# A change to a kernel

A Trainium2 kernel in raw Bass. Each change is traced through the code before it is run; then its result is given, and at the end why.

## The inputs

From the reference program:

~~~python
D_MODEL = 2048
BATCH = 1
SEQ = 256
DEPTH = 1
MEM_LEN = 256
EPS = 1e-6
NEG_INF = -1e30
ROPE_THETA = 500000.0
Q_BLOCK = 128
DA_HEADS = 8
DA_DK = 64
DA_DV = 2 * DA_DK
NSA_HEADS = 16
NSA_GROUPS = 4
NSA_HPG = NSA_HEADS // NSA_GROUPS
NSA_DK = 64
CMP_LEN = 32
CMP_STRIDE = 16
CMP_HIDDEN = 128
SEL_LEN = 64
SEL_TOPK = 16
WINDOW = 512
FORCE_BONUS = 100.0
ROPE_DIM = DA_DK // 4
X_HEADS = 4
X_DH = 128
PEER_HEADS = 8
PEER_NKEYS = 128
PEER_EXPERTS = PEER_NKEYS * PEER_NKEYS
PEER_DQ = 256
PEER_TOPK = 16
PEER_CHUNK = 128
SPLIT_SIZES = (DA_HEADS * 2 * DA_DK, DA_HEADS * 2 * DA_DK, DA_HEADS * DA_DV,
               NSA_HEADS * NSA_DK, 6 * NSA_GROUPS * NSA_DK, NSA_HEADS * 3, 2 * D_MODEL)
IN_COLS = sum(SPLIT_SIZES)
SPLIT_POINTS = [int(o) for o in np.cumsum(SPLIT_SIZES)[:-1]]
kernel_name = 'hybrid_diffattn_nsa_peer_block'
~~~

The reference program's inputs, by name, type and shape:

~~~text
x: float32 [1, 256, 2048]
mem: float32 [1, 256, 2048]
positions: int32 [1, 256]
norm_mix_g: float32 [1, 2048]
w_in: float32 [1, 2048, 9776]
da_lambda_q1: float32 [1, 64]
da_lambda_k1: float32 [1, 64]
da_lambda_q2: float32 [1, 64]
da_lambda_k2: float32 [1, 64]
da_subln_g: float32 [1, 128]
nsa_cmp_pos: float32 [1, 32, 64]
nsa_cmpk_w1: float32 [1, 2048, 128]
nsa_cmpk_w2: float32 [1, 128, 64]
nsa_cmpv_w1: float32 [1, 2048, 128]
nsa_cmpv_w2: float32 [1, 128, 64]
w_branch_da: float32 [1, 1024, 2048]
w_branch_nsa: float32 [1, 1024, 2048]
w_out: float32 [1, 2048, 2048]
norm_x_g: float32 [1, 2048]
norm_mem_g: float32 [1, 2048]
w_xq: float32 [1, 2048, 512]
w_xkv: float32 [1, 2048, 1024]
w_xo: float32 [1, 512, 2048]
norm_ffn_g: float32 [1, 2048]
peer_wq: float32 [1, 2048, 2048]
peer_keys1: float32 [1, 128, 128]
peer_keys2: float32 [1, 128, 128]
peer_u: float32 [1, 16384, 2048]
peer_v: float32 [1, 16384, 2048]
norm_final_g: float32 [2048]
~~~

## The kernel

This version passes the check below. Parts that the changes do not touch are left out, as marked.

~~~python
import math
from contextlib import ExitStack
import numpy as np
import concourse.bass as bass
from concourse import mybir
F32 = mybir.dt.float32
U32 = mybir.dt.uint32
I32 = mybir.dt.int32
F32R = mybir.dt.float32r
ALU = mybir.AluOpType
ACT = mybir.ActivationFunctionType
AX = mybir.AxisListType
P = 128
D = 2048
S = 256
C = S // P
KT = D // P
NW = 512
PIECES = 8
# ... lines 20 to 25 stand in the diff
N_H, N_G, N_DK = 16, 4, 64
ZQ, ZK, ZV, NQ, NKV = 0, 1024, 2048, 3072, 4096
QKV_COLS = NKV + 6 * N_G * N_DK
NG_COLS = N_H * 3
BG = QKV_COLS + NG_COLS
K_CMP, V_CMP, K_SEL, V_SEL, K_WIN, V_WIN = (NKV + 256 * n for n in range(6))
ATT_SCALE = DA_DK ** -0.5
# ... lines 33 to 41 left out
T_KV, T_QKV, T_NG, T_BG, T_BR, T_WO, T_XQ, T_XO, T_PQ = 0, 2, 13, 14, 22, 26, 30, 31, 32
N_TILES = 36
N_QKV, N_BG, N_BR, N_WO, N_PQ = 11, 8, 4, 4, 4
# ... lines 45 to 47 left out
G_OT, G_MIX, G_X2, G_QX, G_OX, G_X3, G_PQ = 64, 72, 80, 88, 90, 92, 100
# ... lines 49 to 53 left out
RES_KB = 157
# ... lines 55 to 60 left out
class Chain:
    def __init__(self, eng, sem):
        self.eng, self.sem, self.n, self.var, self.per = eng, sem, 0, None, 0
    def __call__(self, ins):
        self.n += 1
        ins.then_inc(self.sem, 1)
        self.eng.wait_ge(self.sem, self.n if self.var is None else self.var * self.per + self.n)
    def loop(self, var, per):
        self.var, self.per, self.first = var, per, self.n
    def end(self, trips):
        assert self.n - self.first == self.per, (self.n - self.first, self.per)
        self.n += self.per * (trips - 1)
        self.var = None
def block_program(nc, x, mem, positions, norm_mix_g, w_in, lq1, lk1, lq2, lk2, subln_g, cmp_pos, ck1, ck2,
# ... lines 75 to 77 left out
    with ctx:
        def sb(name, shape, dt=F32):
            return ctx.enter_context(nc.sbuf_tensor(name, shape, dt))
        def sem(name):
# ... lines 82 to 90 left out
        xr = at_kb("xr", 48, [P, 2, KT, S], F32R)
# ... lines 92 to 94 left out
        orr = at_kb("orr", RES_KB, [P, 2, KT, S], F32R)
# ... lines 96 to 105 left out
        stage_a = big[:, 1024:2048].rearrange("p (c n) -> p c n", c=C)
# ... lines 107 to 131 left out
        oxr = xr[:, :, 0:X_H, :]
# ... lines 133 to 136 left out
        vmem = sb("vmem", [P, C, NW])
# ... lines 138 to 148 left out
        vc = sb("vc", [N_CMP, N_G * N_DK])
        lamb = sb("lamb", [P, 8])
        subg = sb("subg", [P, DA_DV])
        pos_i = sb("pos_i", [P, C], I32)
        rope = sb("rope", [P, 6, C, ROPE_HALF])
        inv = sb("inv", [P, ROPE_HALF])
        ssq = sb("ssq", [P, 12])
# ... lines 156 to 162 stand in the diff
        rec = sb("rec", [P, 8])
        coef = sb("coef", [P, 4])
        tmp3 = sb("tmp3", [P, 3 * N_DK])
        cs = sb("cs", [P, C, 2, N_CMP])
        cmx = sb("cmx", [P, 4])
        csum = sb("csum", [P, 4])
        vmem_flat = vmem[:, :, :].rearrange("p c n -> p (c n)")
# ... lines 170 to 193 left out
        psum = ctx.enter_context(nc.psum_tensor("banks", [P, 8 * NW], F32))
        B = [psum[:, n * NW:(n + 1) * NW] for n in range(8)]
        vacc = psum[:, 4 * NW:8 * NW]
        mem_landed = [sem(f"mem_landed{c}") for c in range(C)]
        x_landed, small_landed, w1_landed, gmem_landed, gmix_landed, gx_landed, h_landed = map(sem, (
            "x_landed", "small_landed", "w1_landed", "gmem_landed", "gmix_landed", "gx_landed", "h_landed"))
        grow_landed, gfin_landed, out_landed = map(sem, ("grow_landed", "gfin_landed", "out_landed"))
        w_landed = [sem(f"w_landed{r}") for r in range(WR)]
        w_hi, w_split, w_used = sem("w_hi"), sem("w_split"), sem("w_used")
        hi_done = sem("hi_done")
        acc0_ready = sem("acc0_ready")
        nacc0_ready = sem("nacc0_ready")
        acc_free = [sem(f"acc_free{c}") for c in range(C)]
        nacc_free = [sem(f"nacc_free{c}") for c in range(C)]
        tp_ready = [sem(f"tp_ready{b}") for b in range(2)]
        tp_free = [sem(f"tp_free{b}") for b in range(2)]
        consts_ready, sq_done, ms_done, rstd_done, xn_done = map(sem, ("consts_ready", "sq_done", "ms_done", "rstd_done", "xn_done"))
        dve_steps, act_steps, pool_steps = map(sem, ("dve_steps", "act_steps", "pool_steps"))
        angle_ready, sin_done, ng_ready, gn_tanh, gn_done, rope_done = map(sem, ("angle_ready", "sin_done", "ng_ready", "gn_tanh", "gn_done", "rope_done"))
        lam_in, lam_exp = sem("lam_in"), sem("lam_exp")
        blk_ready, hid_ready, hid_done, cmp_ready, cmp_done = map(sem, ("blk_ready", "hid_ready", "hid_done", "cmp_ready", "cmp_done"))
        staged, sc_ready, sc_free, nm_ready, exp_done = map(sem, ("staged", "sc_ready", "sc_free", "nm_ready", "exp_done"))
# ... lines 216 to 222 stand in the diff
        v_landed = [sem(f"v_landed{r}") for r in range(RING)]
        dot_done, v_used, route_scores, route_exp, gelu_done, ga_ready, diag_ready, vacc_free, y_done = map(
            sem, ("dot_done", "v_used", "route_scores", "route_exp", "gelu_done", "ga_ready", "diag_ready", "vacc_free", "y_done"))
        x_v = x[0].rearrange("(c p) d -> p c d", p=P)
        mem_v = mem[0].rearrange("(c p) d -> p c d", p=P)
        out_v = out[0].rearrange("(c p) d -> p c d", p=P)
        N_SMALL = 12
        def pieces_of(m):
            return m.rearrange("(s k p) n -> s p k n", k=KS, p=P)
        block = ctx.enter_context(nc.Block())
        @block.sync
        def _(sp):
            for c in range(C):
                sp.dma_start(mn[:, c, :], mem_v[:, c, :]).then_inc(mem_landed[c], 16)
            sp.dma_start(gmem, norm_mem_g[0].partition_broadcast(P)).then_inc(gmem_landed, 16)
            def load(n, tile, src, cols=NW):
                sp.wait_ge(w_split, tile * PIECES + (n + 1))
                sp.dma_start(wraw[:, n % WR, :, 0:cols], src).then_inc(w_landed[n % WR], 16)
            kv, wi = pieces_of(w_xkv[0]), pieces_of(w_in[0])
            for t in range(2):
                for n in range(PIECES):
                    load(n, T_KV + t, kv[n][:, :, t * NW:(t + 1) * NW])
                    if t == 0 and n == WR - 1:
                        sp.dma_start(xn, x_v).then_inc(x_landed, 16)
                        sp.dma_start(gmix, norm_mix_g[0].partition_broadcast(P)).then_inc(gmix_landed, 16)
            with sp.Fori(0, N_QKV) as i:
                for n in range(PIECES):
                    load(n, i + T_QKV, wi[n][:, :, bass.ds(i * NW, NW)])
            for n in range(PIECES):
                load(n, T_NG, wi[n][:, :, QKV_COLS:BG], NG_COLS)
            for b in range(2):
                sp.wait_ge(tp_ready[b], (G_CMP - 2 + b) // 2 + 1)
            for t, m in enumerate((ck1, cv1)):
                sp.dma_start(w1[:, t, :, :], m[0].rearrange("(l d) h -> d l h", d=64)).then_inc(w1_landed, 16)
            with sp.Fori(0, N_BG) as i:
                for n in range(PIECES):
                    load(n, i + T_BG, wi[n][:, :, bass.ds(i * NW + BG, NW)])
            br = (pieces_of(w_bda[0]), pieces_of(w_bnsa[0]))
            with sp.Fori(0, N_BR) as i:
# ... lines 262 to 270 stand in the diff
                sp.wait_ge(tp_ready[b], (G_X2 - 2 + b) // 2 + 1)
            sp.dma_start(gx, norm_x_g[0].partition_broadcast(P)).then_inc(gx_landed, 16)
            sp.dma_start(grow, norm_ffn_g[0].partition_broadcast(P)).then_inc(grow_landed, 16)
            xq, xo = pieces_of(w_xq[0]), pieces_of(w_xo[0])
            for n in range(PIECES):
                load(n, T_XQ, xq[n])
            for n in range(PIECES):
                load(n, T_XO, xo[n % 2][:, :, n // 2 * NW:(n // 2 + 1) * NW])
            pq = pieces_of(peer_wq[0])
            with sp.Fori(0, N_PQ) as i:
                for n in range(PIECES):
                    load(n, i + T_PQ, pq[n][:, :, bass.ds(i * NW, NW)])
            sp.wait_ge(w_split, N_TILES * PIECES + WR)
            sp.dma_start(gfin[:, :], norm_final_g.partition_broadcast(P)).then_inc(gfin_landed, 16)
            for c in range(C):
                sp.wait_ge(y_done, c + 1)
                sp.dma_start(out_v[:, c, :], xn3[:, c, :]).then_inc(out_landed, 16)
            sp.wait_ge(out_landed, 16 * C)
        @block.gpsimd
        def _(pool):
            link = Chain(pool, pool_steps)
            link(nc.gpsimd.memset(ident[:, :], 0.0))
            nc.gpsimd.affine_select(out=ident[:, :], in_=ident[:, :], compare_op=ALU.not_equal, fill=1.0, base=0,
                                    pattern=[[-1, P]], channel_multiplier=1).then_inc(consts_ready, 1)
            nc.gpsimd.memset(nhalf[:, :], -0.5).then_inc(consts_ready, 1)
            link(nc.gpsimd.memset(causal[:, :], 0.0))
            nc.gpsimd.affine_select(out=causal[:, :], in_=causal[:, :], compare_op=ALU.is_ge, fill=NEG, base=P,
# ... lines 298 to 300 left out
            for m, fill in ((cm_add, NEG), (cm_mul, 0.0)):
                nc.gpsimd.affine_select(out=m[:, :, :], in_=m[:, :, :], compare_op=ALU.is_ge, fill=fill,
# ... lines 303 to 306 left out
            def rsqrt(n, cols=C):
                pool.wait_ge(ms_done, n + 1)
                nc.gpsimd.tensor_tensor(rstd[:, 2 * n:2 * n + cols], msq[:, 2 * n:2 * n + cols], nhalf[:, 0:cols],
                                        ALU.pow).then_inc(rstd_done, 1)
# ... lines 311 to 315 left out
            with pool.Fori(0, N_G) as g:
                for j in range(2):
                    last_q = (11, 14)[j]
                    pool.wait_ge(tp_ready[0], g * 5 + last_q - (1 if j else 0))
                    pool.sem_inc(pool_turns, 1)
                    nc.gpsimd.tensor_copy(dqk[:, :, 0, :], z[:, :, bass.ds(g * 256 + (ZQ + 128 * j), 128)])
                    nc.gpsimd.tensor_copy(dqk[:, :, 1, :], z[:, :, bass.ds(g * 256 + (ZK + 128 * j), 128)]).then_inc(staged, 1)
                    pool.wait_ge(tp_ready[1], g * 5 + last_q - (1 if j else 0))
                    pool.sem_inc(pool_turns, 1)
                    nc.gpsimd.tensor_copy(nqs[:, :, :], z[:, :, bass.ds(g * 256 + (NQ + 128 * j), 128)]).then_inc(staged, 1)
# ... lines 326 to 333 stand in the diff
                if has_v:
                    if not (isinstance(u, int) and u == 1):
                        pool.wait_ge(v_used, u * 16 + (RING - 32))
                        pool.sem_inc(pool_turns, 1)
                    nc.gpsimd.tensor_copy(idx_v[1 - par][:, :], idx_u[1 - par][:, :]).then_inc(idx_v_ready, 1)
                    pool.wait_ge(idx_v_ready, u)
                    pool.sem_inc(pool_turns, 1)
# ... lines 341 to 343 left out
                for j in range(PK):
                    r = j % RING
                    if has_u:
                        pool.wait_ge(dot_done, u * 16 + (j + 1))
                        pool.sem_inc(pool_turns, 1)
                        nc.gpsimd.indirect_dma_start(u_ring[:, r, :], None, peer_u[0],
                                                     bass.IndirectOffsetOnAxis(ap=idx_u[par][:, j:j + 1], axis=0)).then_inc(u_landed[r], 16)
                    if has_v:
                        pool.wait_ge(v_used, u * 16 + (j + 1 - 16))
                        pool.sem_inc(pool_turns, 1)
                        nc.gpsimd.indirect_dma_start(v_ring[:, r, :], None, peer_v[0],
                                                     bass.IndirectOffsetOnAxis(ap=idx_v[1 - par][:, j:j + 1], axis=0)).then_inc(v_landed[r], 16)
            step(0, True, False, 0)
            pool.wait_ge(w_used, N_TILES * PIECES + WR)
            step(1, True, True, 1)
            with pool.Fori(0, PH - 1) as i:
                step(0, True, True, i * 2 + 2)
                step(1, True, True, i * 2 + 3)
            step(0, False, True, UNITS)
# ... lines 363 to 365 left out
        def _(pe):
# ... lines 367 to 372 left out
            def evacuated(n, g=None):
                if g is None:
                    pe.wait_ge(tp_free[n % 2], n // 2 + 2)
                else:
                    pe.wait_ge(tp_free[n % 2], g * (ATT_GROUPS // 2) + (G_ATT // 2 + n // 2 + 2))
            def transposes(n, tiles, g=None):
                bank = tp_begin(n, g)
                pe.sem_inc(pe_turns, 1)
                for src, col in tiles:
                    p, m = src.shape
                    last = nc.tensor.transpose(bank[0:m, col:col + p], src, ident[0:p, 0:p])
                last.then_inc(tp_ready[n % 2], 1)
            def part(tile, acc, n, lhs, bank=0, first=0, final=PIECES - 1, cols=NW):
                pe.wait_ge(w_split, tile * PIECES + (n + 1 + WR))
                for c in range(C):
                    if n == first:
                        pe.wait_ge((acc_free if bank == 0 else nacc_free)[c], acc + 1)
                    for k in range(KS):
                        hi, lo = (lhs[:, t, (n - first) * KS + k, c * P:(c + 1) * P] for t in range(2))
                        w_h, w_l = (ws[:, n % WR, t, k, 0:cols] for t in range(2))
                        dst = B[bank + c][:, 0:cols]
                        nc.tensor.matmul(dst, hi, w_h, start=(n == first and k == 0), stop=False)
                        nc.tensor.matmul(dst, hi, w_l, start=False, stop=False)
                        last = nc.tensor.matmul(dst, lo, w_h, start=False, stop=(n == final and k == KS - 1))
                    if c == C - 1:
                        last.then_inc(w_used, 1)
                    elif n == final:
                        last.then_inc(acc0_ready if bank == 0 else nacc0_ready, 1)
# ... lines 401 to 460 left out
            def values(U, products):
                pe.wait_ge(at_ready, U + 2)
                pe.wait_ge(ev_done, U + 1)
# ... lines 464 to 468 left out
            with pe.Fori(0, N_G) as g:
                for j in range(2):
                    T1, T2, CS, TC = ((0, 1, 4, 5), (6, 7, 8, 9))[j]
                    step = g * 2 + j
                    U = [g * 12 + (6 * j + u) for u in range(6)]
                    def fill(n):
                        part(step + T_BG, step + T_BG, n, xr)
                    def S_(u):
                        c = u % 2
                        nk = (c + 1) * P
                        if u < 2:
                            score(U[u], u, c, [(dT[64 * m:64 * m + 64, 0, c * P:(c + 1) * P], dT[64 * m:64 * m + 64, 1, 0:nk]) for m in range(2)],
                                  step * 2 + (c + 1))
                        else:
                            score(U[u], u, c, [(nqT[:, u // 2 - 1, c * P:(c + 1) * P], kT[:, m, 0:nk]) for m in range(2)])
                    def TP(u):
                        c = u % 2
                        if u < 2:
                            probs_T(U[u], u, c + 1, da_ready, step * 2 + (c + 1))
                        else:
                            probs_T(U[u], u, 2 * (c + 1), exp_done, U[u] + 1 + LAG)
                    def PV(u):
                        c = u % 2
                        a = at[0][:, u % 2, :]
                        kcs = range(c + 1)
                        if u < 2:
                            values(U[u], [(B[7][:, 0:P], [(a[:, kc * P:(kc + 1) * P], z[:, kc, bass.ds(g * 256 + (ZV + 128 * j), 128)]) for kc in kcs])])
                        else:
                            if u == 2:
                                evacuated(TC, g)
                            values(U[u], [
                                (B[7][:, 0:64], [(pcT[:, u // 2 - 1, c * P:(c + 1) * P], vc[:, bass.ds(g * 64, 64)])]),
                                (B[7][:, 64:128], [(a[:, kc * P:(kc + 1) * P], z[:, kc, bass.ds(g * 64 + V_SEL, 64)]) for kc in kcs]),
                                (B[7][:, 128:192], [(a[:, (c + 1 + kc) * P:(c + 2 + kc) * P], z[:, kc, bass.ds(g * 64 + V_WIN, 64)]) for kc in kcs])])
# ... lines 503 to 510 left out
                    fill(0)
                    evacuated(T1, g)
                    S_(0), S_(1)
                    evacuated(T2, g)
                    if j == 0:
                        evacuated(2, g)
                        evacuated(3, g)
                    bank = tp_begin(CS, g)
                    pe.sem_inc(pe_turns, 1)
                    for c in range(C):
                        for t in range(2):
                            last = nc.tensor.matmul(bank[:, (2 * c + t) * N_CMP:(2 * c + t + 1) * N_CMP],
# ... lines 523 to 542 stand in the diff
                c, hf = n // 2, n % 2
# ... lines 544 to 569 stand in the diff
                evacuated(G_X2 + n)
            whole(T_XQ, xr)
            pe.wait_ge(act_steps, 6)
            for c in range(C):
                transposes(G_QX + c, [(stage_b[:, c, t * P:(t + 1) * P], t * P) for t in range(X_H)])
            for c in range(C):
                evacuated(G_QX + c)
                pe.wait_ge(nacc_free[c], 1 + N_BR)
# ... lines 578 to 588 left out
            for c in range(C):
                pe.wait_ge(ev_done, 48 + 2 * c + 2 + 1)
                transposes(G_OX + c, [(ox[:, c, t * P:(t + 1) * P], t * P) for t in range(X_H)])
            for c in range(C):
                evacuated(G_OX + c)
            for n in range(PIECES):
                part(T_XO, T_XO + n // 2, n, oxr, first=n // 2 * 2, final=n // 2 * 2 + 1)
            norm_groups(G_X3, xn3, 3)
            for n in range(8):
                evacuated(G_X3 + n)
            with pe.Fori(0, N_PQ) as i:
                whole(i + T_PQ, xr, i + A_PQ)
# ... lines 601 to 628 left out
        def _(act):
# ... lines 630 to 633 left out
            act.sem_inc(w_split, WR)
            act.sem_inc(w_used, WR)
# ... lines 636 to 646 left out
            def squares(n, c, src, junk):
# ... lines 648 to 650 left out
                A(junk, src, ACT.Square, accum_out=ssq[:, 2 * n + c:2 * n + c + 1]).then_inc(sq_done, 1)
            def hi(n, tile, cols=NW):
                q = n + AHEAD
                act.wait_ge(w_landed[q % WR], tile * (16 * PIECES // WR) + 16 * (q // WR + 1))
                act.wait_ge(w_used, tile * PIECES + (q + 1))
                A(ws[:, q % WR, 0, :, 0:cols], wraw[:, q % WR, :, 0:cols], ACT.Copy).then_inc(w_hi, 1)
# ... lines 657 to 677 left out
            def evac_acc(c, tile, acc, dst, signal):
                if c == 0:
                    act.wait_ge(acc0_ready, acc + 1)
                else:
                    act.wait_ge(w_used, tile * PIECES + (PIECES + WR))
# ... lines 683 to 729 left out
            def exps(U, u, nk, x=0):
                act.wait_ge(nm_ready, U + 1)
                act.wait_ge(pt_ready, U + 1)
                for m in range(2):
                    last = A(Pr[x][:, u % 2, m * nk:(m + 1) * nk], Sc[x][:, u % 2, m * nk:(m + 1) * nk], ACT.Exp,
                             bias=nmx[:, u % 2, m:m + 1], accum_out=sums[:, u, 1 + m:2 + m])
# ... lines 736 to 740 left out
            with act.Fori(0, N_G) as g:
                for j in range(2):
                    T1, T2, CS, TC = ((0, 1, 4, 5), (6, 7, 8, 9))[j]
                    step = g * 2 + j
# ... lines 745 to 753 left out
                    tile = step + T_BG
                    exps(U[0], 0, nks[0])
                    exps(U[1], 1, nks[1])
                    hi(0, tile)
                    act.wait_ge(cm_ready, step + 1)
                    A(cs[:, :, :, :].rearrange("p c t n -> p (c t n)"), cs[:, :, :, :].rearrange("p c t n -> p (c t n)"), ACT.Exp).then_inc(cexp_done, 1)
                    hi(1, tile)
                    copy_pt(U[0], 0, nt[0])
                    exps(U[2], 2, nks[2])
                    hi(2, tile)
                    copy_pt(U[1], 1, nt[1])
                    exps(U[3], 3, nks[3])
                    hi(3, tile)
# ... lines 767 to 769 left out
                    hi(4, tile)
                    copy_pt(U[3], 3, nt[3])
                    exps(U[5], 5, nks[5])
                    hi(5, tile)
                    copy_pt(U[4], 4, nt[4])
                    hi(6, tile)
                    copy_pt(U[5], 5, nt[5])
                    hi(7, tile)
                    for c in range(C):
                        evac_acc(c, step + T_BG, step + T_BG, None, None)
                        A(gates[:, c, bass.ds(g * 1024 + 512 * j, NW)], B[c], ACT.Tanh, scale=0.5).then_inc(acc_free[c], 1)
# ... lines 781 to 793 stand in the diff
            for c in range(C):
                squares(2, c, h[:, c, :], square_b)
            for c in range(C):
                for q in range(4):
                    evac_hi(G_X2 + 4 * c + q, H_X2 + 4 * c + q, xr[:, 0, 4 * q:4 * q + 4, c * P:(c + 1) * P])
            for n in range(PIECES):
                hi(n, T_XQ)
# ... lines 801 to 814 left out
            for n in range(PIECES):
                hi(n, T_XO)
            act.wait_ge(h_done, 2 * N_WO + 2 * X_H)
            for c in range(C):
                squares(3, c, h[:, c, :], square_b)
            for c in range(C):
                for q in range(4):
                    evac_hi(G_X3 + 4 * c + q, H_X3 + 4 * c + q, xr[:, 0, 4 * q:4 * q + 4, c * P:(c + 1) * P])
            def query_tile(i, pieces=PIECES):
                for n in range(pieces):
                    hi(n, i + T_PQ)
                for c in range(C):
                    if c == 0:
                        act.wait_ge(acc0_ready, i + (A_PQ + 1))
                    else:
                        act.wait_ge(w_used, i * PIECES + ((T_PQ + 1) * PIECES + WR))
# ... lines 831 to 836 left out
                for hh in range(2):
                    act.wait_ge(tp_ready[hh], i * 2 + (G_PQ // 2 + 2))
                    A(scores[:, bass.ds(i * 1024 + 512 * hh, 512)] if not isinstance(i, int) else scores[:, i * 1024 + 512 * hh:i * 1024 + 512 * hh + 512],
                      B[2 + hh], ACT.Copy).then_inc(tp_free[hh], 1)
            def route_softmax(u):
                act.wait_ge(route_scores, u + 1)
                A(ex[:, :], sc16[:, :], ACT.Exp, bias=nsc[:, :], accum_out=exs[:, 0:1]).then_inc(route_exp, 1)
# ... lines 844 to 875 left out
        def _(dve):
# ... lines 877 to 882 left out
            dve.sem_inc(ev_done, 1)
# ... lines 884 to 891 left out
            def mean_squares(n, cols=2, count=None):
                dve.wait_ge(sq_done, count)
                V.tensor_scalar(msq[:, 2 * n:2 * n + cols], ssq[:, 2 * n:2 * n + cols], 1.0 / D, EPS, ALU.mult, ALU.add).then_inc(ms_done, 1)
            def scale_rows(n, src, dst, gain):
                dve.wait_ge(rstd_done, n + 1)
                for c in range(C):
                    V.scalar_tensor_tensor(out=dst[:, c, :], in0=src[:, c, :], scalar=rstd[:, 2 * n + c:2 * n + c + 1], in1=gain,
                                           op0=ALU.mult, op1=ALU.mult).then_inc(xn_done, 1)
            def lo(n, tile, cols=NW):
                q = n + AHEAD
                dve.wait_ge(w_hi, tile * PIECES + (q + 1))
                V.tensor_tensor(ws[:, q % WR, 1, :, 0:cols], wraw[:, q % WR, :, 0:cols], ws[:, q % WR, 0, :, 0:cols].bitcast(F32),
                                ALU.subtract).then_inc(w_split, 1)
# ... lines 905 to 939 left out
            V.tensor_scalar(rope[:, 3, :, :], rope[:, 1, :, :], math.pi / 2, None, ALU.add).then_inc(angle_ready, 1)
            link(V.tensor_tensor(lamp[:, 0:64], lam4[:, 0, :], lam4[:, 1, :], ALU.mult))
            link(V.tensor_tensor(lamp[:, 64:128], lam4[:, 2, :], lam4[:, 3, :], ALU.mult))
            V.reduce_sum(lamb[:, 0:2], lamp.rearrange("p (t d) -> p t d", t=2), axis=AX.X).then_inc(lam_in, 1)
# ... lines 944 to 963 left out
            for tiles, parts in ((4, [(ZQ, 32)]), (8, [(NQ, 16)]), (11, [(K_CMP, 4), (K_SEL, 4), (K_WIN, 4)])):
# ... lines 965 to 976 left out
                for c in range(C):
                    for first, n in parts:
                        rotate(c, first, n)
# ... lines 980 to 983 left out
            V.tensor_scalar(gn[:, :, :], gn[:, :, :], 0.5, 0.5, ALU.mult, ALU.add).then_inc(gn_done, 1)
            dve.wait_ge(lam_exp, 1)
            link(V.tensor_tensor(lamb[:, 4:5], lamb[:, 3:4], lamb[:, 2:3], ALU.subtract))
            link(V.tensor_scalar(lamb[:, 5:6], lamb[:, 4:5], -LAMBDA_INIT, None, ALU.add))
            neg_lam = lamb[:, 5:6]
            for t in range(2):
                for c in range(C):
                    dve.wait_ge(tp_free[c], (G_CMP + 2 * t + c) // 2 + 2)
                for lh in range(2):
                    last = V.tensor_tensor(blk[:, t, 16 * lh:16 * lh + 16, :, :],
                                           xsT[:, t, :, 16 * lh:16 * lh + 240].rearrange("p g (n l) -> p l g n", l=16),
                                           posT[:, 16 * lh:16 * lh + 16].unsqueeze(2).unsqueeze(3).broadcast_to([64, 16, N_G, N_CMP]), ALU.add)
                last.then_inc(blk_ready, 1)
            def softmax_in(U, u, nk, mask, x=0):
# ... lines 998 to 1002 left out
                if mask is None:
                    V.tensor_scalar(sv, pv, X_SCALE, None, ALU.mult).then_inc(sc_free, 1)
                else:
                    V.scalar_tensor_tensor(out=sv, in0=pv, scalar=ATT_SCALE, in1=mask.unsqueeze(1).broadcast_to([P, 2, nk]),
                                           op0=ALU.mult, op1=ALU.add).then_inc(sc_free, 1)
                dve.wait_ge(sc_free, U + 1 + LAG)
                link(V.reduce_max(mx[:, b, :], sv, axis=AX.X))
                V.tensor_scalar(nmx[:, b, :], mx[:, b, :], -1.0, None, ALU.mult).then_inc(nm_ready, 1)
            with dve.Fori(0, N_G) as g:
                link.loop(g, ATT_STEPS)
                for j in range(2):
                    CS, TC = ((4, 5), (8, 9))[j]
                    step = g * 2 + j
                    U = [g * 12 + (6 * j + u) for u in range(6)]
                    def SM(u):
                        c = u % 2
                        softmax_in(U[u], u, (c + 1) * P, causal[:, P:2 * P] if c == 0 else causal[:, :])
                    def difference(u):
                        dve.wait_ge(exp_done, U[u] + 1 + LAG)
                        nk = (u + 1) * P
                        p0, p1 = Pr[0][:, u, 0:nk], Pr[0][:, u, nk:2 * nk]
                        link(V.reciprocal(rec[:, 0:2], sums[:, u, 1:3]))
                        V.tensor_scalar(coef[:, 0:1], rec[:, 1:2], neg_lam, None, ALU.mult)
                        link(V.tensor_scalar(p0, p0, rec[:, 0:1], None, ALU.mult))
                        V.scalar_tensor_tensor(out=p0, in0=p1, scalar=coef[:, 0:1], in1=p0, op0=ALU.mult, op1=ALU.add).then_inc(da_ready, 1)
                    def EV(u):
# ... lines 1029 to 1035 stand in the diff
                        link(V.reciprocal(rec[:, 2:5], sums[:, u, 0:3]))
                        link(V.tensor_tensor(coef[:, 1:4], rec[:, 2:5], gn[:, c, bass.ds(g * 12 + (6 * j + 3 * t), 3)], ALU.mult))
                        tv = tmp3[:, :].rearrange("p (b d) -> p b d", b=3)
                        link(V.tensor_tensor(tv, B[7][:, 0:3 * N_DK].rearrange("p (b d) -> p b d", b=3),
# ... lines 1040 to 1045 stand in the diff
                        for c in range(C):
                            last = V.scalar_tensor_tensor(out=cs[:, c, :, :], in0=B[2 + CS % 2][:, 30 * c:30 * c + 30].rearrange("p (t n) -> p t n", t=2),
                                                          scalar=ATT_SCALE, in1=cm_add[:, c, :].unsqueeze(1).broadcast_to([P, 2, N_CMP]),
                                                          op0=ALU.mult, op1=ALU.add)
                        last.then_inc(tp_free[CS % 2], 1)
                        dve.wait_ge(tp_free[CS % 2], g * 5 + (G_ATT // 2 + CS // 2 + 2))
                        flat = cs[:, :, :, :].rearrange("p c t n -> p (c t) n")
                        link(V.reduce_max(cmx[:, :], flat, axis=AX.X))
                        V.tensor_tensor(flat, flat, cmx[:, :].unsqueeze(2).broadcast_to([P, 4, N_CMP]), ALU.subtract).then_inc(cm_ready, 1)
                    def compressed_out():
                        dve.wait_ge(cexp_done, step + 1)
                        flat = cs[:, :, :, :].rearrange("p c t n -> p (c t) n")
                        link(V.reduce_sum(csum[:, :], flat, axis=AX.X))
                        for c in range(C):
                            last = V.tensor_tensor(cs[:, c, :, :], cs[:, c, :, :], cm_mul[:, c, :].unsqueeze(1).broadcast_to([P, 2, N_CMP]), ALU.mult)
                        last.then_inc(cp_ready, 1)
# ... lines 1062 to 1086 stand in the diff
                        dve.wait_ge(acc0_ready, i + (T_BR + 1))
                    else:
                        dve.wait_ge(w_used, i * PIECES + (T_BR * PIECES + 4 + WR))
                    dve.wait_ge(tp_ready[c], i + G_MIX // 2)
                    V.scalar_tensor_tensor(out=stage_a[:, c, :], in0=gates[:, c, bass.ds(i * NW, NW)], scalar=1.0, in1=B[c],
                                           op0=ALU.add, op1=ALU.mult).then_inc(acc_free[c], 1)
                    lo(4 + c, i + T_BR)
                for n in range(6, PIECES):
                    lo(n, i + T_BR)
                for c in range(C):
                    if c == 0:
                        dve.wait_ge(nacc0_ready, i + 1)
                    else:
                        dve.wait_ge(w_used, i * PIECES + ((T_BR + 1) * PIECES + WR))
                        dve.wait_ge(mix_ready, i * 2 + 1)
                    V.scalar_tensor_tensor(out=half_mix, in0=gates[:, c, bass.ds(i * NW + D, NW)], scalar=1.0, in1=B[4 + c],
                                           op0=ALU.add, op1=ALU.mult).then_inc(nacc_free[c], 1)
# ... lines 1104 to 1117 stand in the diff
                    else:
                        dve.wait_ge(w_used, i * PIECES + ((T_WO + 1) * PIECES + WR))
                    hv = h[:, c, bass.ds(i * NW, NW)]
# ... lines 1121 to 1126 stand in the diff
            norm_lo(G_X2, H_X2, xr)
            for n in range(PIECES):
                lo(n, T_XQ)
            def XEV(v):
                c, hp = v // 2, v % 2
                dve.wait_ge(pv_ready, 48 + v + 1 + LAG)
                link(V.reciprocal(rec[:, 0:2], sums[:, v, 1:3]))
                V.tensor_tensor(ox[:, c, 256 * hp:256 * hp + 256].rearrange("p (m d) -> p m d", m=2), B[7][:, 0:256].rearrange("p (m d) -> p m d", m=2),
                                rec[:, 0:2].unsqueeze(2).broadcast_to([P, 2, P]), ALU.mult).then_inc(ev_done, 1)
# ... lines 1136 to 1142 left out
            for n in range(X_H):
                lo(2 * n, T_XO)
                lo(2 * n + 1, T_XO)
                for c in range(C):
                    if c == 0:
                        dve.wait_ge(acc0_ready, T_XO + n + 1)
                    else:
                        dve.wait_ge(w_used, T_XO * PIECES + 2 * n + 2 + WR)
                    hv = h[:, c, n * NW:(n + 1) * NW]
                    V.tensor_tensor(hv, B[c], hv, ALU.add).then_inc(acc_free[c], 1)
                    dve.wait_ge(acc_free[c], T_XO + n + 2)
                    dve.sem_inc(h_done, 1)
# ... lines 1155 to 1157 left out
            norm_lo(G_X3, H_X3, xr)
            for n in range(PIECES):
                lo(n, T_PQ)
# ... lines 1161 to 1170 left out
            def route(u, src, par):
# ... lines 1172 to 1175 left out
                link(V.tensor_tensor(cand[:, :, :], top[:, 0, :].unsqueeze(2).broadcast_to([P, PK, PK]),
# ... lines 1177 to 1180 left out
                V.tensor_scalar(nsc[:, :], sc16[:, 0:1], -1.0, None, ALU.mult).then_inc(route_scores, 1)
# ... lines 1182 to 1195 left out
                V.scalar_tensor_tensor(out=idx_u[par][:, :], in0=e12[:, 0, :], scalar=float(NKEYS), in1=e12[:, 1, :],
                                       op0=ALU.mult, op1=ALU.add).then_inc(idx_ready, 1)
# ... lines 1198 to 1201 left out
            def dot(u, par, j):
# ... lines 1203 to 1205 left out
                V.scalar_tensor_tensor(out=product, in0=u_ring[:, r, :], scalar=1.0, in1=xn3[:, par, :], op0=ALU.mult, op1=ALU.mult,
                                       accum_out=dots[:, par, j:j + 1]).then_inc(dot_done, 1)
            def weigh(u, par):
                dve.wait_ge(gelu_done, u + 1)
                V.tensor_tensor(ga[:, par, :], act_u[:, :], gw[:, par, :], ALU.mult).then_inc(ga_ready, 1)
            def add_out(u, par):
                dve.wait_ge(v_used, u * 16 + (16 + RING))
                V.tensor_tensor(h[:, par, :], vacc, h[:, par, :], ALU.add).then_inc(vacc_free, 1)
# ... lines 1214 to 1229 left out
            def step(u, par, add, route_next):
# ... lines 1231 to 1265 left out
            for c in range(C):
# ... lines 1267 to 1270 left out
                V.scalar_tensor_tensor(out=xn3[:, c, :], in0=h[:, c, :], scalar=rstd[:, 2 * n:2 * n + 1], in1=gfin[:, :],
                                       op0=ALU.mult, op1=ALU.mult).then_inc(y_done, 1)
# ... lines 1273 to 1291 left out
~~~

## The check

Each version is built for the chip and then run in the instruction-level simulator with its race detector on. The run must end, and the outputs must be finite and agree with the reference within bounds. A version can fail by a data race, a semaphore race, a deadlock, NaN or inf, wrong values, a read of memory that it has not written, or a refusal by the build. The simulator fills memory that was never written with NaN and refuses most reads of bytes that still belong to an earlier tile.

## Change 1, to the kernel above

~~~diff
--- before.py
+++ after.py
@@ -20,6 +20,7 @@
 KS = KT // PIECES
 WR = 4
 AHEAD = 3
+MIX_AFTER = 2
 EPS = 1e-6
 NEG = -1e30
 DA_H, DA_DK, DA_DV = 8, 64, 128
@@ -156,7 +157,7 @@
         msq = sb("msq", [P, 12])
         rstd = sb("rstd", [P, 12])
         nhalf = sb("nhalf", [P, 16])
-        ms16 = sb("ms16", [P, 3, 16])
+        ms2 = sb("ms2", [P, 3, 2])
         mx = sb("mx", [P, 2, 2])
         nmx = sb("nmx", [P, 2, 2])
         sums = sb("sums", [P, 6, 4])
@@ -216,7 +217,7 @@
         da_ready, pt_ready, at_ready, pv_ready, ev_done = map(sem, ("da_ready", "pt_ready", "at_ready", "pv_ready", "ev_done"))
         map0_done = sem("map0_done")
         cm_ready, cexp_done, cp_ready = map(sem, ("cm_ready", "cexp_done", "cp_ready"))
-        subln_ms, subln_rstd, subln_done, mix_ready, h_done = map(sem, ("subln_ms", "subln_rstd", "subln_done", "mix_ready", "h_done"))
+        subln_sq, subln_ms, subln_rstd, subln_done, mix_ready, h_done = map(sem, ("subln_sq", "subln_ms", "subln_rstd", "subln_done", "mix_ready", "h_done"))
         idx_ready, idx_v_ready = map(sem, ("idx_ready", "idx_v_ready"))
         pool_turns, pe_turns, dve_turns = map(sem, ("pool_turns", "pe_turns", "dve_turns"))
         u_landed = [sem(f"u_landed{r}") for r in range(RING)]
@@ -262,9 +263,13 @@
                 for n in range(PIECES):
                     load(n, i + T_BR, br[n // 4][n % 4][:, :, bass.ds(i * NW, NW)])
             wo = pieces_of(w_out[0])
+            for n in range(WR):
+                load(n, T_WO, wo[n][:, :, 0:NW])
             sp.wait_ge(w_used, T_WO * PIECES + WR)
             sp.dma_start(h[:, :, :], x_v).then_inc(h_landed, 16)
-            with sp.Fori(0, N_WO) as i:
+            for n in range(WR, PIECES):
+                load(n, T_WO, wo[n][:, :, 0:NW])
+            with sp.Fori(1, N_WO) as i:
                 for n in range(PIECES):
                     load(n, i + T_WO, wo[n][:, :, bass.ds(i * NW, NW)])
             for b in range(2):
@@ -326,8 +331,8 @@
                     if j == 0:
                         nc.gpsimd.tensor_copy(kks[:, 0, :, :], z[:, :, bass.ds(g * 64 + K_SEL, 64)])
                         nc.gpsimd.tensor_copy(kks[:, 1, :, :], z[:, :, bass.ds(g * 64 + K_WIN, 64)]).then_inc(staged, 1)
-            pool.wait_ge(subln_ms, 1)
-            nc.gpsimd.tensor_tensor(ms16[:, 2, :], ms16[:, 1, :], nhalf[:, :], ALU.pow).then_inc(subln_rstd, 1)
+                    pool.wait_ge(subln_ms, g * 2 + j + 1)
+                    nc.gpsimd.tensor_tensor(ms2[:, 2, :], ms2[:, 1, :], nhalf[:, 0:C], ALU.pow).then_inc(subln_rstd, 1)
             rsqrt(2)
             rsqrt(3)
             def step(par, has_u, has_v, u):
@@ -523,20 +528,22 @@
                                                     nqT[:, t, c * P:(c + 1) * P], kcT[:, bass.ds(g * N_CMP, N_CMP)],
                                                     start=True, stop=True)
                     last.then_inc(tp_ready[CS % 2], 1)
-                    fill(1), fill(2)
+                    fill(1)
                     TP(0), S_(2)
+                    fill(2)
+                    PV(0), TP(1), S_(3)
                     fill(3)
-                    PV(0), TP(1), S_(3)
-                    fill(4)
                     PV(1), TP(2), S_(4)
                     pe.wait_ge(cp_ready, step + 1)
                     transposes(TC, [(cs[:, c, t, :], (2 * t + c) * P) for t in range(2) for c in range(C)], g)
+                    fill(4)
+                    PV(2), TP(3), S_(5)
                     fill(5)
-                    PV(2), TP(3), S_(5)
+                    PV(3), TP(4)
                     fill(6)
-                    PV(3), TP(4)
+                    PV(4), TP(5)
                     fill(7)
-                    PV(4), TP(5), PV(5)
+                    PV(5)
             pe.wait_ge(ev_done, 48 + 1)
             pe.wait_ge(sc_free, 48 + LAG)
             for n in range(4):
@@ -544,26 +551,38 @@
                 transposes(G_OT + n, [(z[:, c, NQ + (4 * hf + t) * P:NQ + (4 * hf + t + 1) * P], t * P) for t in range(4)])
             for n in range(4):
                 c, hf = n // 2, n % 2
-                if hf == 0:
-                    pe.wait_ge(subln_done, c + 1)
+                if n == 0:
+                    pe.wait_ge(subln_done, C * DA_H)
                 transposes(G_OT + 4 + n, [(z[:, c, ZQ + (4 * hf + t) * P:ZQ + (4 * hf + t + 1) * P], t * P) for t in range(4)])
             for n in range(8):
                 evacuated(G_OT + n)
-            with pe.Fori(0, N_BR) as i:
-                for n in range(PIECES):
-                    if n < 4:
-                        part(i + T_BR, i + T_BR, n, orr[:, :, 0:8, :], final=3)
-                    else:
-                        part(i + T_BR, i, n, orr[:, :, 8:16, :], bank=4, first=4)
+            def branch_part(i, n):
+                if n < 4:
+                    part(i + T_BR, i + T_BR, n, orr[:, :, 0:8, :], final=3)
+                else:
+                    part(i + T_BR, i, n, orr[:, :, 8:16, :], bank=4, first=4)
+            def mix_transposes(i):
                 for c in range(C):
                     pe.wait_ge(mix_ready, i * 2 + (c + 1))
                     pe.wait_ge(tp_free[c], i + (G_MIX // 2 + 1))
                     for t in range(4):
                         last = nc.tensor.transpose(B[2 + c][:, t * P:(t + 1) * P], stage_a[:, c, t * P:(t + 1) * P], ident[:, :])
                     last.then_inc(tp_ready[c], 1)
-            for n in range(2):
-                evacuated(G_X2 - 2 + n)
-            with pe.Fori(0, N_WO) as i:
+            for n in range(PIECES):
+                branch_part(0, n)
+            with pe.Fori(1, N_BR) as i:
+                for n in range(PIECES):
+                    if n == MIX_AFTER:
+                        mix_transposes(i - 1)
+                    branch_part(i, n)
+            for n in range(PIECES):
+                if n == MIX_AFTER:
+                    mix_transposes(N_BR - 1)
+                if n == PIECES - KS:
+                    for b in range(2):
+                        evacuated(G_X2 - 2 + b)
+                part(T_WO, T_WO, n, xr)
+            with pe.Fori(1, N_WO) as i:
                 whole(i + T_WO, xr)
             norm_groups(G_X2, xn2, 2)
             for n in range(8):
@@ -781,13 +800,22 @@
             for n in range(8):
                 c, hf, first = (n % 4) // 2, n % 2, 8 if n < 4 else 0
                 evac_hi(G_OT + n, H_OT + n, orr[:, 0, first + 4 * hf:first + 4 * hf + 4, c * P:(c + 1) * P])
-            with act.Fori(0, N_BR) as i:
-                for n in range(PIECES):
-                    hi(n, i + T_BR)
+            def mix_hi(i):
                 for c in range(C):
                     act.wait_ge(tp_ready[c], i + (G_MIX // 2 + 1))
                     A(xr[:, 0, bass.ds(i * 4, 4), c * P:(c + 1) * P], four(c), ACT.Copy).then_inc(hi_done, 1)
-            with act.Fori(0, N_WO) as i:
+            for n in range(PIECES):
+                hi(n, T_BR)
+            with act.Fori(1, N_BR) as i:
+                for n in range(PIECES):
+                    if n == MIX_AFTER:
+                        mix_hi(i - 1)
+                    hi(n, i + T_BR)
+            for n in range(PIECES):
+                if n == MIX_AFTER:
+                    mix_hi(N_BR - 1)
+                hi(n, T_WO)
+            with act.Fori(1, N_WO) as i:
                 for n in range(PIECES):
                     hi(n, i + T_WO)
             act.wait_ge(h_done, 2 * N_WO)
@@ -1029,7 +1057,14 @@
                         c = u % 2
                         dve.wait_ge(pv_ready, U[u] + 1 + LAG)
                         if u < 2:
-                            V.tensor_copy(z[:, c, bass.ds(g * 256 + (ZQ + 128 * j), 128)], B[7][:, 0:P]).then_inc(ev_done, 1)
+                            out_u = z[:, c, bass.ds(g * 256 + (ZQ + 128 * j), 128)]
+                            V.tensor_copy(out_u, B[7][:, 0:P]).then_inc(ev_done, 1)
+                            dve.wait_ge(ev_done, U[u] + 2)
+                            V.scalar_tensor_tensor(out=tmp3[:, 0:P], in0=out_u, scalar=1.0, in1=out_u, op0=ALU.mult, op1=ALU.mult,
+                                                   accum_out=ms2[:, 0, c:c + 1]).then_inc(subln_sq, 1)
+                            if c == 1:
+                                dve.wait_ge(subln_sq, step * 2 + 2)
+                                V.tensor_scalar(ms2[:, 1, :], ms2[:, 0, :], 1.0 / DA_DV, EPS, ALU.mult, ALU.add).then_inc(subln_ms, 1)
                             return
                         t = u // 2 - 1
                         link(V.tensor_copy(sums[:, u, 0:1], csum[:, 2 * c + t:2 * c + t + 1]))
@@ -1040,6 +1075,12 @@
                                              coef[:, 1:4].unsqueeze(2).broadcast_to([P, 3, N_DK]), ALU.mult))
                         V.reduce_sum(z[:, c, bass.ds(g * 256 + (NQ + 128 * j + 64 * t), 64)],
                                      tmp3[:, :].rearrange("p (b d) -> p d b", b=3), axis=AX.X).then_inc(ev_done, 1)
+                    def head_norm():
+                        dve.wait_ge(subln_rstd, step + 1)
+                        for c in range(C):
+                            out_u = z[:, c, bass.ds(g * 256 + (ZQ + 128 * j), 128)]
+                            V.scalar_tensor_tensor(out=out_u, in0=out_u, scalar=ms2[:, 2, c:c + 1], in1=subg[:, :],
+                                                   op0=ALU.mult, op1=ALU.mult).then_inc(subln_done, 1)
                     def compressed_in():
                         dve.wait_ge(tp_ready[CS % 2], g * 5 + (G_ATT // 2 + CS // 2 + 1))
                         dve.wait_ge(tp_ready[1], g * 5 + (12, 15)[j])
@@ -1062,25 +1103,16 @@
                     tile = step + T_BG
                     SM(0), SM(1), difference(0), lo(0, tile), compressed_in(), difference(1), lo(1, tile)
                     compressed_out(), SM(2), lo(2, tile), EV(0), SM(3), lo(3, tile), EV(1), SM(4), lo(4, tile), EV(2)
-                    SM(5), lo(5, tile), EV(3), lo(6, tile), EV(4), lo(7, tile), EV(5)
+                    SM(5), lo(5, tile), EV(3), head_norm(), lo(6, tile), EV(4), lo(7, tile), EV(5)
                 link.end(N_G)
-            dve.wait_ge(ev_done, 48 + 1)
-            sq = stage_a.rearrange("p c n -> p (c n)")
-            for c in range(C):
-                link(V.tensor_tensor(sq, z[:, c, 0:1024], z[:, c, 0:1024], ALU.mult))
-                link(V.reduce_sum(ms16[:, 0, 8 * c:8 * c + 8], sq.rearrange("p (h d) -> p h d", h=DA_H), axis=AX.X))
-            V.tensor_scalar(ms16[:, 1, :], ms16[:, 0, :], 1.0 / DA_DV, EPS, ALU.mult, ALU.add).then_inc(subln_ms, 1)
-            dve.wait_ge(subln_rstd, 1)
-            for c in range(C):
-                o = z[:, c, 0:1024].rearrange("p (h d) -> p h d", h=DA_H)
-                link(V.tensor_tensor(o, o, ms16[:, 2, 8 * c:8 * c + 8].unsqueeze(2).broadcast_to([P, DA_H, DA_DV]), ALU.mult))
-                V.tensor_tensor(o, o, subg[:, :].unsqueeze(1).broadcast_to([P, DA_H, DA_DV]), ALU.mult).then_inc(subln_done, 1)
             for n in range(8):
                 c, hf, first = (n % 4) // 2, n % 2, 8 if n < 4 else 0
                 evac_lo(G_OT + n, H_OT + n, [orr[:, t, first + 4 * hf:first + 4 * hf + 4, c * P:(c + 1) * P] for t in range(2)])
-            with dve.Fori(0, N_BR) as i:
+            def branch_tile(i):
                 for c in range(C):
                     for n in range(2 * c, 2 * c + 2):
+                        if n == MIX_AFTER and not isinstance(i, int):
+                            mix_lo(i - 1)
                         lo(n, i + T_BR)
                 for c in range(C):
                     if c == 0:
@@ -1104,14 +1136,12 @@
                     dve.wait_ge(nacc_free[c], i + 2)
                     dve.wait_ge(acc_free[c], i + (T_BR + 2))
                     V.tensor_tensor(stage_a[:, c, :], stage_a[:, c, :], half_mix, ALU.add).then_inc(mix_ready, 1)
+            def mix_lo(i):
                 for c in range(C):
                     dve.wait_ge(hi_done, i * 2 + (H_MIX + c + 1))
                     V.tensor_tensor(xr[:, 1, bass.ds(i * 4, 4), c * P:(c + 1) * P], B[2 + c].rearrange("p (t s) -> p t s", t=4),
                                     xr[:, 0, bass.ds(i * 4, 4), c * P:(c + 1) * P].bitcast(F32), ALU.subtract).then_inc(tp_free[c], 1)
-            dve.wait_ge(h_landed, 16)
-            with dve.Fori(0, N_WO) as i:
-                for n in range(PIECES):
-                    lo(n, i + T_WO)
+            def residual(i):
                 for c in range(C):
                     if c == 0:
                         dve.wait_ge(acc0_ready, i + (T_WO + 1))
@@ -1121,6 +1151,19 @@
                     V.scalar_tensor_tensor(out=hv, in0=B[c], scalar=0.5, in1=hv, op0=ALU.mult, op1=ALU.add).then_inc(acc_free[c], 1)
                     dve.wait_ge(acc_free[c], i + (T_WO + 2))
                     dve.sem_inc(h_done, 1)
+            branch_tile(0)
+            with dve.Fori(1, N_BR) as i:
+                branch_tile(i)
+            for n in range(PIECES):
+                if n == MIX_AFTER:
+                    mix_lo(N_BR - 1)
+                lo(n, T_WO)
+            dve.wait_ge(h_landed, 16)
+            residual(0)
+            with dve.Fori(1, N_WO) as i:
+                for n in range(PIECES):
+                    lo(n, i + T_WO)
+                residual(i)
             mean_squares(2, count=6)
             dve.wait_ge(gx_landed, 16)
             scale_rows(2, h, xn2, gx)
~~~

### Trace

1. Hunks in order.
 - `MIX_AFTER = 2`; `ms16` [P,3,16] becomes `ms2` [P,3,2]; a new semaphore `subln_sq`.
 - SP: T_WO pieces 0..3 load before the `w_used` wait and the `h` DMA; pieces 4..7 after; the loop starts at 1.
 - Pool: the pow moves into every (g, j) step.
 - PE: attention fills 1..7 are respaced; the `subln_done` wait becomes `C * DA_H`; mix transposes of tile i-1 move inside tile i.
 - ACT: `mix_hi` moves likewise.
 - DVE: `EV(u<2)` squares through `tmp3`; new `head_norm`; the block after the loop goes; `branch_tile`, `mix_lo` and `residual` are restructured.

2. `ms2` operands. `accum_out=ms2[:, 0, c:c + 1]` is [P,1], in the form `dot` uses. `tmp3[:, 0:P]` takes 128 of 192 columns. The pow uses `nhalf[:, 0:C]`, two columns against `ms2[:, 1, :]`, all SBUF, so legal for GpSimd. No read of `ms16` remains in the diff.

3. Is `out_u` landed when squared? `ev_done` starts at 1 (`dve.sem_inc(ev_done, 1)`), so after EV of unit U it is U+2, and the wait is `U[u] + 2`. First trip: U=0, value 2. Last da unit: U=43, value 45. The same-engine read-after-write that the Trainium skill's VectorE page warns of is covered by a semaphore. `subln_sq` gains 2 per step; the wait `step * 2 + 2` is 2, 8 (step 3), 16 (step 7). It covers both accumulators.

4. Can `ms2` be overwritten early? Row 0 of step s+1 is written by DVE after `head_norm` waited `subln_rstd >= s+1`, which follows Pool's read of row 1, itself after the row 0 read signalled `subln_ms`. Row 2 of step s+1 is written by Pool after `subln_ms >= s+2`, signalled by a DVE instruction that follows step s's `head_norm` and several waits on later DVE results. VectorE is strict FIFO, so those reads are past. `tmp3`: EV(5)'s read of the preceding step is followed by waits on later DVE completions before EV(0) writes; EV(1)'s junk is complete at the `subln_sq` wait before EV(2). Closed.

5. Can Pool's new wait deadlock? Pool reaches `subln_ms, g * 2 + j + 1` after staging step s. That value needs EV(1) of step s, which needs only that staging. Staging of step s+1 is needed by PE's step s+1, and it already waits on step s's transposes. DVE waits `subln_rstd, step + 1` after EV(3); Pool holds nothing else at that point. No cycle. The total of `subln_done` is 8 steps x 2 = 16 = `C * DA_H`.

6. Attention order. `hi(n)` waits `w_used >= tile*8 + n+4`, with 4 preset, so it needs fill(n-1). `fill(n)` needs `w_split >= tile*8+n+5`, with 4 preset and 3 pieces ahead, so it needs lo(n-3).
 - hi(2) precedes copy_pt(1): fill(1) is issued before TP(0).
 - hi(3) follows exps(3): it needs fill(2), which precedes PV(0) and S_(3).
 - hi(4): fill(3), before PV(1). hi(5): fill(4), before PV(2). hi(6): fill(5), before PV(3). hi(7): fill(6), before PV(4).
 - DVE: EV(0) comes after lo(2), needing fill(1); EV(1) after lo(3), needing fill(2); EV(2) after lo(4), needing fill(3); EV(3) after lo(5), needing fill(4); EV(4) after lo(6), needing fill(5); EV(5) after lo(7), needing fill(6). Each fill stands ahead of the matching PV.
 - In the other direction, fill(5) needs lo(2), fill(6) lo(3), fill(7) lo(4); all precede the EVs that PE has yet to feed.
 ACT lines 767-769 are left out; the relative order of TP, PV, S_ and TC on PE is unchanged. Closed.

7. SP order. Load n needs piece n-4 split. T_WO piece 3 needs all T_BR pieces split, the last by lo(4) of the last branch tile; lo(4) needs hi(4), fed by earlier loads. Then `w_used >= T_WO*8+4` needs part 7 of that tile, which needs the same lo(4). Pieces 0..2, wanted by hi(5..7) there, are already issued. Piece 4 then needs lo(5), which needs piece 0. No cycle. The `h` DMA has the same wait as before; the placement of `h` is in left-out lines, but the wait covers every matmul reading `orr`.

8. Does mix for tile i-1 read `stage_a` before the next writes? PE at i=1 runs parts 0 and 1, then waits `mix_ready >= 1, 2`, signalled at the end of `branch_tile(0)`. DVE's next write to `stage_a[:, c]` waits `tp_ready[c] >= i + 36`: for i=1 that is 37, the value after mix 0; for i=3 it is 39, after mix 2. This write also follows part 3, which PE issues after the transposes, so the wait is satisfiable.

9. Banks B[2], B[3]. `mix_transposes(i)` waits `tp_free[c] >= i+37`, the value after mix i-1 is evacuated by the convention of `evacuated` (group 36+i-1 gives i+37). `mix_lo` waits `hi_done`, so the ACT and DVE reads of one bank are ordered. Branch parts use B[0], B[1], B[4], B[5], so there is no PSUM collision.

10. Are all `xr` tiles ready in T_WO? Part n reads k-tiles 2n and 2n+1. Parts 0 and 1 need mix 0; `mix_transposes(2)` already waited for mix 1 evacuated. Parts 2..5 use k-tiles 4..11, mixes 1 and 2; `mix_transposes(3)`, ahead of part 2, waits `tp_free >= 40`, mix 2. Parts 6 and 7 use mix 3; at n == 6 `evacuated(78)` and `evacuated(79)` wait 41, mix 3 by both banks. DVE signals only after its low half, which itself followed ACT's high half. Closed with values.

11. Deadlock in the mix tail? ACT hi(1) of T_WO needs part 0, which needs lo(5) of tile 3 and `acc_free >= 31`; branch tile 3 leaves 26+3+2 = 31. Then `mix_hi(3)` needs mix 3 transposed, after part 1, which needs lo(6). DVE lo(0), lo(1), `mix_lo(3)` follow in the same order. In the loop, hi(0), hi(1), mix, hi(2) match lo(0), lo(1), mix, lo(2). `h_done` totals 2 + 6 = 8.

12. Removed `dve.wait_ge(ev_done, 48 + 1)`: it protected the z reads by the removed block. The next `stage_a` write follows evacuations of G_OT, which PE starts after `ev_done >= 49`. Removed links lie outside `link.loop`, and no link was added inside, so the `ATT_STEPS` assertion holds.

13. New Python-int calls such as `bass.ds(0, 512)` and `bass.ds(12, 4)` are static slices by meaning; nothing printed refuses them, and how the builder takes them is not shown. A `Fori` start of 1 is likewise unshown.

14. Nothing fails. The riskiest new access is T_WO parts reading `xr` while the last mix is still being evacuated; `evacuated(G_X2 - 2 + b)` before part 6 and `tp_free >= 40` before part 2 close it. The forecast is a pass.

Verdict before the run: it passes the check (chance of passing: 83 in 100).

### Result

The version passed the check.

## Why change 1 passed

A near version deadlocked:

~~~text
DeadlockException: Deadlock detected!
simulate(): machine quiescent with 17 timeline(s) still parked — deadlock:
  core 0 I-3136: parked on SemWait { wait: SyncWait { sync_type: semaphore, id: 117, ant_name: Some("w_split"), wait_mode: sem_ge_imm, wait_value: Some(213), wait_reg: None }, receive_overhead_ns: 12 }
  core 0 I-327: parked on SemWait { wait: SyncWait { sync_type: semaphore, id: 117, ant_name: Some("w_split"), wait_mode: sem_ge_reg, wait_value: None, wait_reg: Some("SP_tmp_324") }, receive_overhead_ns: 0 }
[cut]
~~~

From that version to this one:

~~~diff
--- before.py
+++ after.py
@@ -270,5 +270,5 @@
             for n in range(WR, PIECES):
                 load(n, T_WO, wo[n][:, :, 0:NW])
-            with sp.Fori(1, N_WO - 1) as i:
+            with sp.Fori(1, N_WO) as i:
                 for n in range(PIECES):
                     load(n, i + T_WO, wo[n][:, :, bass.ds(i * NW, NW)])
@@ -571,5 +571,5 @@
             for n in range(PIECES):
                 branch_part(0, n)
-            with pe.Fori(1, N_BR - 1) as i:
+            with pe.Fori(1, N_BR) as i:
                 for n in range(PIECES):
                     if n == MIX_AFTER:
@@ -583,5 +583,5 @@
                         evacuated(G_X2 - 2 + b)
                 part(T_WO, T_WO, n, xr)
-            with pe.Fori(1, N_WO - 1) as i:
+            with pe.Fori(1, N_WO) as i:
                 whole(i + T_WO, xr)
             norm_groups(G_X2, xn2, 2)
@@ -807,5 +807,5 @@
             for n in range(PIECES):
                 hi(n, T_BR)
-            with act.Fori(1, N_BR - 1) as i:
+            with act.Fori(1, N_BR) as i:
                 for n in range(PIECES):
                     if n == MIX_AFTER:
@@ -816,5 +816,5 @@
                     mix_hi(N_BR - 1)
                 hi(n, T_WO)
-            with act.Fori(1, N_WO - 1) as i:
+            with act.Fori(1, N_WO) as i:
                 for n in range(PIECES):
                     hi(n, i + T_WO)
@@ -1153,5 +1153,5 @@
                     dve.sem_inc(h_done, 1)
             branch_tile(0)
-            with dve.Fori(1, N_BR - 1) as i:
+            with dve.Fori(1, N_BR) as i:
                 branch_tile(i)
             for n in range(PIECES):
@@ -1161,5 +1161,5 @@
             dve.wait_ge(h_landed, 16)
             residual(0)
-            with dve.Fori(1, N_WO - 1) as i:
+            with dve.Fori(1, N_WO) as i:
                 for n in range(PIECES):
                     lo(n, i + T_WO)
~~~

The place that could most easily break is the peeled tile: trip 0 moves out of the loop, so `Fori(1, N_BR)` must still give tiles 1, 2, 3. It does if the second argument is an exclusive stop, and the near version shows that.

With `Fori(1, N_BR - 1)` PE, ACT and DVE run tiles 22, 23, 24 and skip 25, while SP's `Fori(0, N_BR)` still loads four. Waits are absolute, `tile * PIECES + (n + 1 + WR)`: part 0 of T_WO needs 26·8+0+5 = 213, the printed immediate. After tile 24 `w_split` stands likely at 4+3+200 = 207 (the first AHEAD splits are left out). SP's piece 7 of tile 25 needs 208, a register wait, which fits I-327. I-3136 is then likely PE's `part(T_WO, T_WO, 0, xr)`. ACT's `hi(0, T_WO)` needs `w_landed[3]` at 848; 51 loads give 816.

The `N_WO - 1` loops on SP, PE, ACT and DVE would drop tile 29 likewise (not run alone). Rule, from the code: a tile that PE, ACT and DVE all skip leaves `w_split`, `w_hi` and `w_used` 8 lower than the later absolute waits on them count on; the message gives the 213.

On a chip. No chip run of this version is shown, and a pass in the simulator leaves that open.

The trace in hindsight. The trip counts decide the near version's case. Step 11 assumed them (`h_done` 2 + 6 = 8), and step 13 left the loop's start open ("A `Fori` start of 1 is likewise unshown"); the result settles that, and the static `bass.ds` slices too. Step 11 is false in "`acc_free >= 31`" and "26+3+2 = 31": `part` waits `acc + 1` = 26 + 1 = 27, and branch tile 3 leaves 3 + 22 + 2 = 27, so the conclusion stands. Step 6 rests partly on left-out ACT lines and step 7 on the left-out place of `h`.

To carry over. When a first trip is peeled from a loop whose waits count absolute tiles, check on every engine that the peeled trip plus the loop's start and stop cover each tile once.
